# A change to a kernel

A Trainium2 kernel in raw Bass. Each change is traced through the code before it is run; then its result is given, and at the end why.

## The inputs

From the reference program:

~~~python
D_MODEL = 1024
BATCH = 1
SEQ = 256
DEPTH = 1
HEAD_DIM = 64
ROT_DIM = HEAD_DIM // 4
ROPE_THETA = 500000.0
NORM_EPS = 1e-6
NEG_INF = -1e30
BIG = 1e30
A_HEADS = 8
A_BLOCK = 256
A_TOPK = 3
A_QBLOCK = 64
B_HEADS = 8
B_KV_HEADS = 2
B_GROUP = B_HEADS // B_KV_HEADS
CMP_LEN = 32
CMP_STRIDE = 16
CMP_HIDDEN = 256
SLC_BLOCK = 64
SLC_TOPN = 16
WINDOW = 512
B_QBLOCK = 64
PEER_HEADS = 8
PEER_NKEYS = 128
PEER_N = PEER_NKEYS * PEER_NKEYS
PEER_QDIM = 256
PEER_HALF = PEER_QDIM // 2
PEER_TOPK = 16
PEER_CHUNK = 128
A_WIDTH = A_HEADS * HEAD_DIM
B_WIDTH = B_HEADS * HEAD_DIM
B_KV_WIDTH = B_KV_HEADS * HEAD_DIM
N_BRANCH = 2
IN_COLS = 3 * A_WIDTH + B_WIDTH + 6 * B_KV_WIDTH + 3 * B_HEADS + N_BRANCH * D_MODEL
DEPTH_2 = 2
N_MIXERS = 2
N_ATTN_LAYERS = (DEPTH_2 + 1) // 2
N_POOL_LAYERS = DEPTH_2 // 2
GRID_W = 64
EPS = 1e-6
N_HEADS = D_MODEL // HEAD_DIM
N_KV_HEADS = 4
GQA_GROUP = N_HEADS // N_KV_HEADS
Q_BLOCK = 128
ROPE_THETA_2 = 10000.0
ROPE_PAIRS = HEAD_DIM // 4
def setup_inputs(seed=0):
    out = dict(first_inputs(seed))
    for name, value in second_inputs(seed + 1).items():
        if name != "x":
            out[name + "_2"] = value
    return out
def setup_inputs(seed=0):
    import zlib
    import numpy as np
    out = dict(_drawn_inputs(seed))
    spreads = {}
    factors = {'b_merge': 2.994,
     'a_q_g': 4.592,
     'a_k_g': 3.921,
     'b_q_g': 3.898,
     'b_kc_g': 6.066,
     'b_ks_g': 5.519,
     'b_kw_g': 5.397,
     'cmp_pos_k': 4.72,
     'cmp_k_b1': 8.0,
     'cmp_k_b2': 8.0,
     'cmp_v_b1': 5.614,
     'cmp_v_b2': 3.386,
     'attn_norm_2': 4.946,
     'attn_q_gain_2': 8.0,
     'attn_k_gain_2': 7.574,
     'xattn_norm_2': 7.773,
     'mem_norm_2': 5.405,
     'ffn_conv_b_2': 3.004}
    for name, (base, spread) in spreads.items():
        noise = np.random.default_rng([zlib.crc32(name.encode()), seed]).standard_normal(out[name].shape)
        drawn = base * np.exp(spread * noise) if base else spread * noise
        out[name] = __import__('jax').numpy.asarray(drawn.astype(out[name].dtype))
    for name, factor in factors.items():
        out[name] = (out[name] * factor).astype(out[name].dtype)
    return out
~~~

## The kernel

This version passes the check below. Parts that the changes do not touch are left out, as marked.

~~~python
from contextlib import ExitStack
import numpy as np
import concourse.bass as bass
from concourse import mybir
F32 = mybir.dt.float32
F32R = mybir.dt.float32r
U32 = mybir.dt.uint32
BF16 = mybir.dt.bfloat16
ALU = mybir.AluOpType
ACT = mybir.ActivationFunctionType
AXX = mybir.AxisListType.X
P = 128
S = 256
T = S // P
D = 1024
KD = D // P
# ... lines 17 to 45 left out
N_CAND = sum(n * width for _, n, width in CAND_ROWS)
def weight_units():
# ... lines 48 to 54 left out
    for i in range(DEPTH2):
# ... lines 56 to 59 left out
        out += [("xq", i, c) for c in range(KD)] + [("xo", i, k) for k in range(KD)]
        if i == 0:
            out += [("xk", 1, c) for c in range(2, 4)]
        out += [("ffu", i, c) for c in range(2 * NF)] + [("ffd", i, k) for k in range(NF)]
# ... lines 64 to 72 left out
def bank_groups():
# ... lines 74 to 84 left out
    for hp in range(4):
        out += [(("pq", g), "a") for g in (2 * hp, 2 * hp + 1)] + [(("sc", m), "a") for m in (2 * hp, 2 * hp + 1)]
# ... lines 87 to 90 left out
    for i in range(DEPTH2):
# ... lines 92 to 98 left out
        out += [(("xq", i, g), "a") for g in range(4)] + [(("yx", i, h), "d") for h in range(X_HEADS)]
        out += [(("xk", 1, 1), "a")] if i == 0 else []
        out += [(("ffu", i, f), "d") for f in range(NF)]
    return out
GROUPS = bank_groups()
GROUP = {name: q for q, (name, _) in enumerate(GROUPS)}
RING = 4
def freed(q):
    who = GROUPS[q][1]
    return who, sum(1 for _, w in GROUPS[:q + 1] if w == who)
FILLED = {"attn": 0, "ffn0": 1, "x1": 3}
NORMS = ["norm1", "mem", "norm2", "attn", "x0", "ffn0", "pool", "x1", "ffn1", "final"]
TURNS = ["norm1", "norm2", "mem0", "mem1", "attn", "x0", "ffn0", "x1", "ffn1"]
GAINS_OF = TURNS + ["pool"]
WIDE = ["out", "xv0", "peer", "xv1", "wo", "xo0", "ffd0", "xo1", "ffd1"]
JOBS = {"ab": 0, "self": 24, "x0": 40, "x1": 44}
# ... lines 115 to 120 left out
SM = Columns()
IDENT, EPSC, GAINS, IOTA = SM.take(P), SM.take(1), SM.take(len(GAINS_OF) * KD), SM.take(NKEYS)
# ... lines 123 to 129 left out
def block_stack(nc: bass.Bass, x, mem, weights, expert_u, expert_v, small, layer1, band, wide_gains, out):
    with ExitStack() as ctx:
        def sb(name, shape, dt=F32):
            return ctx.enter_context(nc.sbuf_tensor(name, shape, dt))
        def sem(name):
            return ctx.enter_context(nc.semaphore(name))
        smalls = sb("smalls", [P, SM.at])
# ... lines 137 to 152 left out
        PS = [ctx.enter_context(nc.psum_tensor(f"bank{b}", [P, 512], F32)) for b in range(8)]
        ident = smalls[:, IDENT]
        iota = smalls[:, IOTA]
        eps = smalls[:, EPSC]
        gains = smalls[:, GAINS].rearrange("p (n k) -> p n k", k=KD)
        conv = smalls[:, CONV].rearrange("p (i f c) -> p i f c", i=DEPTH2, c=4)
        pkeys = smalls[:, PKEYS].rearrange("p (h n) -> p h n", h=2)
        rope1 = smalls[:, ROPE1].rearrange("p (c t j) -> p c t j", c=2, t=T)
        rope2 = smalls[:, ROPE2].rearrange("p (c t a j) -> p c t a j", c=2, t=T, a=2)
        def tensor(scope, name, *dims, dt=F32):
            return scope.enter_context(nc.sbuf_tensor(name, [P, *dims], dt))
# ... lines 164 to 177 left out
        H1 = mgate[:, 0:4, :, :].rearrange("p k b s -> p (k b s)").rearrange("p (t d) -> p t d", t=T)
# ... lines 179 to 223 left out
        Hp = tensor(choice, "Hp", T, D)
# ... lines 225 to 229 left out
        pq = area(pick, c, 16, S)
# ... lines 231 to 242 left out
        onehot16 = pq[:, :, :].rearrange("p a t -> p (a t)").bitcast(BF16).rearrange("p (j n) -> p j n", j=TOPK)
# ... lines 244 to 273 left out
        H2 = tensor(second, "H2", T, D)
# ... lines 275 to 338 left out
        norm_a, norm_d = sem("norm_hi_by_scalar"), sem("norm_lo_by_vector")
# ... lines 340 to 358 left out
        def bank(name):
            return PS[4 + GROUP[name] % RING]
        def wait_full(eng, name):
            eng.wait_ge(bank_full, sum(1 for n, _ in GROUPS[:GROUP[name] + 1] if n[0] not in ("ya", "yb", "y2", "pt2", "yx")))
# ... lines 363 to 396 left out
        def units_to(name):
            kind, at = name[0], name[1:]
            last = {
                "win": lambda: ("win", at[0], 3), "qkv": lambda: ("qkv", at[0], 3), "mg": lambda: ("mg", 2 * at[0] + 1),
                "hid": lambda: ("cmp", at[0], 3), "up": lambda: ("up", at[0]), "pq": lambda: ("wq", 2 * at[0] + 1),
                "xk": lambda: ("xk", at[0], 2 * at[1] + 1), "xq": lambda: ("xq", at[0], 2 * at[1] + 1),
                "ffu": lambda: ("ffu", at[0], 2 * at[1] + 1), "py": lambda: ("pool", 0),
# ... lines 404 to 406 left out
        def units_of_turn(name):
            first = {"norm1": ("win", 0, 0), "norm2": ("wq", 0), "attn": ("qkv", 0, 0), "x": ("xq",), "ffn": ("ffu",)}
# ... lines 409 to 465 left out
        def pair_bank(use, j):
            return PS[j % 2] if use == "ab" else PS[j % 4]
        def turned_bank(use, j):
            return PS[2 + j % 2] if use == "ab" else bank(("pt2", j % 2))
# ... lines 470 to 473 left out
        USES = {
            "ab": (list(a_jobs()) + list(b_jobs()), SMx, Pr, PT),
            "self": (list(self_jobs()), None, Pr2, PT2), "x0": (list(cross_jobs(0)), None, Pr2, PT2),
            "x1": (list(cross_jobs(1)), None, Pr2, PT2),
# ... lines 478 to 491 left out
        def _(sp):
# ... lines 493 to 504 left out
            sp.dma_start(smalls[:, SMALL1:], small[:, SMALL1:]).then_inc(in_more, 16)
# ... lines 506 to 510 left out
            def load_early(e):
                at, n, _ = early_raw(e)
# ... lines 513 to 516 left out
            for t in range(T):
                sp.wait_ge(wide_out, 4 * WIDE.index("xv0") + 2 * (t + 1))
                sp.dma_start(park[2][:, t * D:(t + 1) * D], Hp[:, t, :]).then_inc(v_parked[t], 16)
# ... lines 520 to 588 left out
            sp.dma_start(bandm[:, :, :], band).then_inc(in_band, 16)
            whole = len(UNITS) // RAW * RAW
            load_turns(n + 4 * RAW, whole)
            load_units(whole, len(UNITS))
            for t in range(T):
                for h in range(2):
                    sp.wait_ge(final_h, 2 * t + h + 1)
                    cols = slice(h * 512, (h + 1) * 512)
                    sp.dma_start(out[0, tok(t), cols], H2[:, t, cols]).then_inc(stored[2 * t + h], 16)
            for done in stored:
                sp.wait_ge(done, 16)
        @block.tensor
        def _(pe):
            state = {"frees": 0}
            def mm(out, lhsT, rhs, start, stop, **kw):
                ins = pe.matmul(out, lhsT, rhs, start=start, stop=stop, **kw)
                if state["frees"]:
                    ins.then_inc(w_freed, 1)
                    state["frees"] = 0
                return ins
            def mm3(out, left, right, start, stop, **kw):
                for n, (a, b) in enumerate(((0, 0), (0, 1), (1, 0))):
                    ins = mm(out, left(a), right(b), start and n == 0, stop and n == 2, **kw)
                return ins
            def weights_of(*name):
                u = UNIT[name]
                pe.wait_ge(*lo_made(u))
                state["frees"] = u not in (0, FIRST2)
                return lambda part: wsplit[:, u % NSPLIT, part, :]
            def tiles_of(w, **sizes):
                return lambda part: w(part).rearrange("p (k n) -> p k n", **sizes)
            def open_bank(name):
                q = GROUP[name]
# ... lines 622 to 637 stand in the diff
            def feature_tile(out, unit, src, fresh=None):
                w = tiles_of(weights_of(*unit), k=KD)
                for k in range(KD):
                    wait_turned(fresh, k)
                    ins = mm3(out, lambda a: w(a)[:, k, :], lambda b: src[:, b, k, :], k == 0, k == KD - 1)
                return ins
            def feature_groups(kind, units, groups, src, fresh=None):
                for g in groups:
                    b = open_bank(kind + (g,))
                    for c in range(2):
                        ins = feature_tile(b[:, c * S:(c + 1) * S], units + (2 * g + c,), src, fresh if g == c == 0 else None)
                    ins.then_inc(bank_full, 1)
            def token_major(kind, blocks, src, fresh, last_width=512):
                for n in range(blocks):
                    banks = [open_bank((kind, n, t)) for t in range(T)]
                    width = last_width if n == blocks - 1 else 512
                    for q in range(4):
                        w = tiles_of(weights_of(kind, n, q), k=2)
                        wait_turned(fresh if n == 0 else None, 2 * q + 1)
                        for t in range(T):
                            for k in range(2):
                                ins = mm3(banks[t][:, 0:width], lambda a: src[:, a, 2 * q + k, tok(t)],
                                          lambda b: w(b)[:, k, 0:width], q == k == 0, q == 3 and k == 1)
                            if q == 3:
                                ins.then_inc(bank_full, 1)
            def wide(name, unit, src, kt, ready):
                if WIDE.index(name):
                    wait_wide(pe, WIDE[WIDE.index(name) - 1])
                def products(k, w, t):
                    for h in range(2):
                        ins = mm3(PS[2 * t + h][:, :], lambda a: src[:, a, k, tok(t)],
                                  lambda b: w(b)[:, h * 512:(h + 1) * 512], k == 0, k == kt - 1)
                    return ins
# ... lines 671 to 685 left out
            def turn_compressed():
                pe.wait_ge(cmp_prob, 1)
                for m in range(4):
                    b = open_bank(("pct", m))
                    for s in range(2):
                        for t in range(T):
                            ins = pe.transpose(b[0:N_CMP, s * S + t * P:s * S + (t + 1) * P],
                                               scmp[:, (2 * m + s) * T + t, 0:N_CMP], ident)
                    ins.then_inc(bank_full, 1)
            def attention(use):
                jobs, _, Pb, Tb = USES[use]
                j0, n = JOBS[use], len(jobs)
                for step in range(n + 3):
                    if step < n:
# ... lines 700 to 702 left out
                        for t in range(T):
                            qs = job["q"](t)
                            for d, q in enumerate(qs):
                                ins = mm(PS[j % 2][:, t * S:(t + 1) * S], q, job["k"][d], d == 0, d == len(qs) - 1)
                        ins.then_inc(s_full, 1)
                    if 2 <= step <= n + 1:
# ... lines 709 to 712 left out
                        for kt, t, at in turned_blocks(use):
                            ins = pe.transpose(PS[2 + j % 2][:, at:at + P], Pb[:, j % 3, t, kt * P:(kt + 1) * P], ident)
                        ins.then_inc(t_full, 1)
                    if step >= 3:
                        job, j = jobs[step - 3], j0 + step - 3
                        b = open_bank(job["y"])
# ... lines 719 to 723 left out
            def attention_by_pairs(use):
                jobs, Sb, Pb, Tb = USES[use]
                j0, n = JOBS[use], len(jobs) // 2
                for step in range(n + 2):
# ... lines 728 to 734 left out
                            w = seen(use, t)
                            for i in range(2):
                                job = jobs[2 * step + i]
                                ins = mm(pair_bank(use, j + i)[:, t * S:t * S + w], job["q"](t), job["k"][:, 0:w], True, True)
                                if t == T - 1:
                                    ins.then_inc(s_full, 1)
                    if 1 <= step <= n:
                        for i in range(2):
                            j = j0 + 2 * (step - 1) + i
                            pe.wait_ge(s_prob, j + 1)
                            if step >= 2:
                                pe.wait_ge(t_out, j - 1)
                            for kt, t, at in turned_blocks(use):
                                ins = pe.transpose(turned_bank(use, j)[:, at:at + P], Pb[:, j % 4, t, kt * P:(kt + 1) * P], ident)
                            ins.then_inc(t_full, 1)
                    if step >= 2:
                        pair, j = jobs[2 * (step - 2):2 * (step - 1)], j0 + 2 * (step - 2)
                        if (use, step - 2) == ("ab", A_HEADS // 2):
                            turn_compressed()
                        if pair[0]["first"]:
                            b = open_bank(pair[0]["y"])
                        for job in pair:
                            if job["cmp"] is not None:
                                g, h = job["cmp"]
                                wait_freed(pe, ("pct", h // 2))
                                mm(b[job["rows"], 0:S], kvc[0:N_CMP, 1, g, :], pcT[0:N_CMP, h, :], True, False)
                        pe.wait_ge(t_out, j + 2)
                        products = value_products(use, pair[0])
                        for kt, at, width, to, start, stop in products:
                            for i, job in enumerate(pair):
                                first = job["first"] and job["cmp"] is None
                                last = job["y"][0] != "yb" or job["cmp"] is None
                                ins = mm(b[job["rows"], to:to + width], job["v"](kt), flat(Tb[:, (j + i) % 2, :, :])[:, at:at + width],
                                         first and start, last and stop)
# ... lines 769 to 775 stand in the diff
                wait_freed(pe, ("win", N_WIN - 1, 0))
                wait_freed(pe, ("win", N_WIN - 1, 1))
                for g in range(KV_HEADS):
                    for par in range(2):
                        for t in range(T):
                            ins = mm(b[HD * par:HD * par + HD, g * P + t * HD:g * P + (t + 1) * HD],
                                     projv[:, t, heads_v(at, g)], ident[:, par::2], True, True)
                ins.then_inc(bank_full, 1)
            def merge_gates(gs):
                for g in gs:
                    b = open_bank(("mg", g))
                    for c in range(2):
                        ins = feature_tile(b[:, c * S:(c + 1) * S], ("mg", 2 * g + c), HT)
                    ins.then_inc(bank_full, 1)
            merge_gates(range(4))
            pe.wait_ge(blocks_done, 2)
            for kv in range(2):
                b = open_bank(("hid", kv))
                for q in range(4):
                    w = tiles_of(weights_of("cmp", kv, q), k=4)
                    for kk in range(4):
                        k = 4 * q + kk
                        ins = mm3(b[0:2 * N_CMP, 0:CMP_HID], lambda a: blocksT[:, a, kv, k, :, :].rearrange("p g n -> p (g n)"),
                                  lambda c: w(c)[:, kk, :], k == 0, k == 15)
                ins.then_inc(bank_full, 1)
            merge_gates([4])
            pe.wait_ge(in_layer1, 16)
            for kv in range(2):
                b = open_bank(("hidT", kv))
                pe.wait_ge(cmp_gelu, kv + 1)
                for k in range(2):
                    ins = pe.transpose(b[:, k * 32:k * 32 + 2 * N_CMP], hid[0:2 * N_CMP, kv, k * P:(k + 1) * P],
                                       ident[0:2 * N_CMP, 0:2 * N_CMP])
                ins.then_inc(bank_full, 1)
            merge_gates([5])
            for kv in range(2):
                b = open_bank(("c2", kv))
# ... lines 813 to 819 left out
            b = open_bank(("kcT",))
            pe.wait_ge(cmp_key, 1)
            for g in range(KV_HEADS):
                ins = mm(b[HD * g:HD * g + HD, 0:N_CMP], kvc[0:N_CMP, 0, g, :], ident[0:N_CMP, 0:N_CMP], True, True)
            ins.then_inc(bank_full, 1)
            merge_gates([7])
            pe.wait_ge(head_done, 4)
            for m in range(7):
                b = open_bank(("qkt", m))
                for s in range(2):
                    for t in range(T):
                        ins = pe.transpose(b[:, s * S + t * P:s * S + (t + 1) * P],
                                           projq[:, t, (2 * m + s) * P:(2 * m + s + 1) * P], ident)
                ins.then_inc(bank_full, 1)
            wait_freed(pe, ("qkt", 3))
            wait_freed(pe, ("kcT",))
            for h in range(B_HEADS):
                g, r = h // 4, h % 4
                if r == 0:
                    b = open_bank(("scmp", g))
                for t in range(T):
                    ins = mm(b[:, (2 * r + t) * 16:(2 * r + t) * 16 + N_CMP], qkT[HD * g:HD * g + HD, 4 + r, tok(t)],
                             kcT[HD * g:HD * g + HD, 0:N_CMP], True, True)
                if r == 3:
                    ins.then_inc(bank_full, 1)
            wait_freed(pe, ("qkt", 6))
            attention_by_pairs("ab")
            wait_freed(pe, ("yb", 3))
            for f in range(KD):
                b = open_bank(("up", f))
                w = tiles_of(weights_of("up", f), k=8)
                for br in range(2):
                    for k in range(4):
                        ins = mm3(b[:, br * S:(br + 1) * S], lambda a: w(a)[:, 4 * br + k, :],
# ... lines 854 to 860 stand in the diff
                if t == 0:
                    feature_groups(("pq",), ("wq",), range(2 * hp, 2 * hp + 2), HT, "norm2")
                b = open_bank(("sc", m))
                wait_freed(pe, ("pq", 2 * hp + 1))
                for s in range(4):
                    ins = mm(b[:, s * P:(s + 1) * P], pq[:, 4 * hp + s, tok(t)], pkeys[:, s % 2, :], True, True)
                ins.then_inc(bank_full, 1)
                if m == 3:
                    pe.wait_ge(hT_made, 1)
                    turn("mem0", memN)
            feature_groups(("xk", 0), ("xk", 0), range(4), memT, "mem0")
            wide("xv0", ("xv", 0), memT, KD, lambda k: None)
            wait_wide(pe, "xv0")
            turn("mem1", memN)
            def early_step(e, k):
                at, n, turn_of = early_raw(e)
                if k == 0:
                    pe.wait_ge(early_landed[n], 16 * turn_of)
                    state["bank"] = open_bank(("ua", e))
                tokens = hT32 if e < BEFORE else hT32_moved
                ins = mm(state["bank"][:, 0:S], at[:, k * NKEYS:(k + 1) * NKEYS], tokens[:, k, :], k == 0, k == KD - 1)
                if k == KD - 1:
                    ins.then_inc(bank_full, 1)
            state["frees"] = True
            for e in range(BEFORE):
                for k in range(KD):
                    early_step(e, k)
            pe.wait_ge(ex_done, 1)
            for m in range(3):
                b = open_bank(("et", m))
                for t in range(T):
                    src = ex[:, m, t, :] if m < 2 else tvk[:, t, :, :].rearrange("p k h -> p (k h)")
                    ins = pe.transpose(b[:, tok(t)], src, ident)
                ins.then_inc(bank_full, 1)
            for g in range(S // 4):
                pe.wait_ge(hot_by_d, g + 1)
                if g >= 2:
                    pe.wait_ge(hot_out, g - 1)
                for j in range(4):
                    if j == 0:
                        pe.wait_ge(hot_by_a, g + 1)
                    if j == POOL_TOKEN:
                        pe.wait_ge(hot_by_p, g + 1)
                    ins = pe.matmul(PS[g % 2][:, j:512:4], hots[:, g % 2, 0, j, :], hots[:, g % 2, 1, j, :],
                                    start=True, stop=True)
                ins.then_inc(hot_full, 1)
                for n in range((EARLY - BEFORE - 1) * KD):
                    if n * (S // 4) // ((EARLY - BEFORE - 1) * KD) == g:
                        if n == 0:
                            pe.wait_ge(hT_moved, 1)
                        early_step(BEFORE + n // KD, n % KD)
            for k in range(KD):
                early_step(EARLY - 1, k)
            def times_u(e, s):
                pe.wait_ge(u_lo, e + (1 - EARLY))
                if not isinstance(e, int) or e >= EARLY + 2:
                    pe.wait_ge(a_gelu, e - (1 + EARLY))
                w = tiles_of(lambda part: wsplit[:, s, part, :], k=KD)
                for k in range(KD):
                    ins = mm3(PS[s][:, 0:S], lambda a: w(a)[:, k, :], lambda b: HT[:, b, k, :], k == 0, k == KD - 1)
                ins.then_inc(a_full, 1)
            def times_v(e, s, stop=False, start=False):
                pe.wait_ge(v_lo, e + 1)
                pe.wait_ge(a_w, e + (1 + BEGIN))
                for t in range(T):
                    if stop and t:
                        ins.then_inc(wide_done, 1)
                    for h in range(2):
# ... lines 929 to 934 stand in the diff
                times_v(e, e % 2, start=e == 0)
            pe.wait_ge(hot_out, S // 4)
            times_u(EARLY, 0)
            times_v(EARLY - 1, 1)
            times_v(EARLY, 0)
            times_u(EARLY + 1, 1)
            with pe.Fori(EARLY // 2 + 1, NKEYS // 2) as i:
                for s in range(2):
                    times_u(i * 2 + s, s)
                    times_v(i * 2 + (s - 1), 1 - s)
            times_v(NKEYS - 1, 1, stop=True)
            pe.wait_ge(in_memT, 64)
            def mem_key(g, c):
                if c == 0:
                    open_bank(("xk", 1, g))
                b = bank(("xk", 1, g))
                w = tiles_of(weights_of("xk", 1, 2 * g + c), k=KD)
                for k in range(KD):
                    ins = mm3(b[:, c * S:(c + 1) * S], lambda a: w(a)[:, k, :],
                              lambda p: oT[:, p, k, :] if g == 0 else (memk_hi, memk_lo)[p][:, k, :], k == 0, k == KD - 1)
                if c == 1:
                    ins.then_inc(bank_full, 1)
            pe.wait_ge(wide_out, 4 * WIDE.index("peer") + GROUP["xk", 1, 0] % RING + 1)
            mem_key(0, 0)
            turn("attn", H2)
            mem_key(0, 1)
            token_major("qkv", 3, HT, "attn")
            wide("xv1", ("xv", 1), oT, KD, lambda k: None)
            for m in range(5):
                b = open_bank(("qkt2", m))
                pe.wait_ge(head_done, 6 if m < 4 else 7)
                for s in range(2):
                    for t in range(T):
                        ins = pe.transpose(b[:, s * S + t * P:s * S + (t + 1) * P],
                                           qkv[:, t, (2 * m + s) * P:(2 * m + s + 1) * P], ident)
                ins.then_inc(bank_full, 1)
            wait_freed(pe, ("qkt2", 4))
            wait_wide(pe, "xv1")
            attention_by_pairs("self")
            wide("wo", ("wo",), oT, KD, lambda k: wait_freed(pe, ("y2", k)))
            for i in range(DEPTH2):
                if i:
                    mem_key(2, 0)
                    pe.wait_ge(norm_h, 2 * (NORMS.index("pool") + 1))
                    pe.wait_ge(in_band, 16)
                    for g in range(4):
                        if g == 2:
                            mem_key(2, 1)
                        b = open_bank(("pm", g))
                        for c in range(2):
                            for s in range(T):
                                at = (2 * g + c) * P
                                ins = mm(b[:, c * S:(c + 1) * S], H2[:, s, at:at + P], bandm[:, 2 * g + s, :], s == 0, s == 1)
                        ins.then_inc(bank_full, 1)
                    def maps(t, g2, w):
                        b = open_bank(("py", t, g2))
                        for u in range(2):
                            for c in range(2):
                                ct = 4 * g2 + 2 * u + c
                                at = (2 * u + c) * S
                                ins = mm3(b[:, u * S:(u + 1) * S], lambda a: oT[:, a, ct, tok(t)],
                                          lambda v: w(v)[:, at:at + S], c == 0, c == 1)
                        ins.then_inc(bank_full, 1)
                    for g2 in range(2):
                        w = weights_of("pool", g2)
                        pe.wait_ge(pool_lo, 4 * (g2 + 1))
# ... lines 1001 to 1007 stand in the diff
                wait_freed(pe, ("xq", i, 3))
                pe.wait_ge(in_kv, 16 * (i + 1))
                if i:
                    pe.wait_ge(in_k1, 16)
                attention(f"x{i}")
                wide(f"xo{i}", ("xo", i), oT, KD, lambda k: wait_freed(pe, ("yx", i, k // 2)))
# ... lines 1014 to 1020 stand in the diff
                wide(f"ffd{i}", ("ffd", i), ff, NF, lambda k: pe.wait_ge(conv_m, NF * i + k + 1))
        @block.gpsimd
        def _(pool):
            def lo_turn(i, n0, slots):
                for s in slots:
                    pool.wait_ge(w_hi, i * RAW + (s + 1))
                    pool.tensor_tensor(wsplit[:, s % NSPLIT, 1, :], sb_raw(n0 + s), f32(wsplit[:, s % NSPLIT, 0, :]),
                                       ALU.subtract).then_inc(lo_made(n0 + s)[0], 1)
            odd = range(1, RAW, 2)
            with pool.Fori(0, CHOICE // RAW) as i:
                lo_turn(i, 0, odd)
            with pool.Fori(CHOICE // RAW, FIRST2 // RAW) as i:
                lo_turn(i, CHOICE, range(RAW))
            wait_first_units_used(pool)
            wait_freed(pool, ("et", 2))
            for g in range(S // 4):
                if g >= 2:
                    pool.wait_ge(hot_full, g - 1)
                n = 4 * g + POOL_TOKEN
                pool.tensor_scalar(hots[:, g % 2, 1, POOL_TOKEN, :], iota, eT[:, 1, n:n + 1], eT[:, 2, n:n + 1],
                                   ALU.is_equal, ALU.mult).then_inc(hot_by_p, 1)
            def u_second_part(s):
                pool.tensor_tensor(wsplit[:, s, 1, :], raw0[:, s, :], f32(wsplit[:, s, 0, :]), ALU.subtract).then_inc(u_lo, 1)
            pool.wait_ge(u_lo, 1)
            for e in range(1, 4):
                pool.wait_ge(u_hi, e + 1)
                u_second_part(e % 2)
            pool.wait_ge(in_more, 16)
            for n in range(2):
                gain = smalls[:, HG2][:, n * HD:(n + 1) * HD].rearrange("p (a x j) -> p a x j", a=2, x=2)
                for w, (turned, x) in enumerate(((0, 0), (1, 1), (0, 1), (1, 0))):
                    ins = pool.tensor_tensor(ropeg[:, n, w, :, :, :], rope2[:, turned, :, :, :],
                                             gain[:, :, x, :].unsqueeze(1).to_broadcast([P, T, 2, 16]), ALU.mult)
            ins.then_inc(ropeg_made, 1)
# ... lines 1055 to 1063 left out
        def _(act):
# ... lines 1065 to 1079 left out
            def norm_sums(name, src, H, ready):
# ... lines 1081 to 1085 left out
                for t in range(T):
                    ready(t)
                    act.activation(H[:, t, :], src[:, t, :], ACT.Square, accum_out=stat[:, t:t + 1]).then_inc(norm_sq, 1)
# ... lines 1089 to 1093 left out
            def norm_out(name, dst):
                i, n = TURNS.index(name), GAINS_OF.index(name)
                for b in range(4):
                    act.wait_ge(norm_t, 4 * i + b + 1)
                    for c in (2 * b, 2 * b + 1):
                        act.activation(dst[:, 0, c, :], PS[b][:, (c % 2) * S:(c % 2 + 1) * S], ACT.Copy,
                                       scale=gains[:, n, c:c + 1]).then_inc(norm_a, 1)
# ... lines 1101 to 1113 left out
            def attention(use):
                jobs, _, Pb, Tb = USES[use]
                j0, n = JOBS[use], len(jobs)
                for step in range(n + 2):
                    if step < n:
# ... lines 1119 to 1122 left out
                        for t in range(T):
                            ins = act.activation(Pb[:, j % 3, t, :], PS[j % 2][:, t * S:(t + 1) * S], ACT.Exp, bias=att[:, 0, j % 4, t:t + 1],
                                                 scale=1.0, accum_out=att[:, 1, j % 4, t:t + 1])
                        ins.then_inc(s_exp, 1)
                    if step >= 2:
# ... lines 1128 to 1131 left out
                        act.activation(flat(Tb[:, j % 2, :, :]), PS[2 + j % 2][:, :], ACT.Copy).then_inc(t_out, 1)
# ... lines 1133 to 1165 left out
            act.dma_start(smalls[:, 0:SMALL1], small[:, 0:SMALL1]).then_inc(in_small, 16)
            act.wait_ge(in_small, 16)
            norm_sums("norm1", X1, H1, lambda t: act.wait_ge(in_x[t], 16))
            split_to(3)
            norm_out("norm1", HT)
# ... lines 1171 to 1181 left out
            def merge_gates(gs):
                for g in gs:
                    full(("mg", g))
                    for c in range(2):
                        n = 2 * g + c
                        ins = act.activation(mgate[:, n % KD, n // KD, :], bank(("mg", g))[:, c * S:(c + 1) * S],
                                             ACT.Sigmoid, bias=smalls[:, BMERGE][:, n:n + 1])
# ... lines 1189 to 1210 left out
            norm_sums("mem", memN, Hp, lambda t: act.wait_ge(in_mem, 16))
            split_to(units_to(("out",)) + 2)
            norm_sums("norm2", X1, Hp, after_wide("out"))
            split_to(units_to(("out",)) + 3)
            act.dma_start(park[0], X1[:, :, :].rearrange("p t d -> p (t d)")).then_inc(x_parked, 16)
            norm_out("norm2", HT)
            for c in range(KD):
                n = GAINS_OF.index("norm2")
                if c % 2 == 0:
                    act.wait_ge(norm_d, KD * TURNS.index("norm2") + c + 2)
                ins = act.activation(hT32[:, c, :], PS[c // 2][:, (c % 2) * S:(c % 2 + 1) * S], ACT.Copy, scale=gains[:, n, c:c + 1])
            ins.then_inc(hT_made, 1)
            for m in range(8):
# ... lines 1224 to 1226 left out
                if t == 0:
                    for g in (2 * hp, 2 * hp + 1):
                        copy_bank(("pq", g), pq[:, 2 * g:2 * g + 2, :])
# ... lines 1230 to 1235 left out
            for t in range(T):
                wait_wide_done(act, "xv0", t)
                for h in range(2):
                    act.activation(Hp[:, t, h * 512:(h + 1) * 512], PS[2 * t + h][:, :], ACT.Copy).then_inc(wide_out, 1)
# ... lines 1240 to 1268 left out
            for g in range(S // 4):
# ... lines 1270 to 1272 left out
                act.activation(gates[:, :, 4 * g:4 * g + 4], PS[g % 2][:, :].rearrange("p (i t) -> p i t", t=4),
# ... lines 1274 to 1279 left out
            def first_part(landed, turn, used, count, made, slot, src):
                act.wait_ge(landed, turn)
                act.wait_ge(used, count)
                act.activation(wsplit[:, slot, 0, :], src, ACT.Copy).then_inc(made, 1)
            def gelu(e, s):
                act.wait_ge(a_full, e + (1 - EARLY))
                act.wait_ge(a_w, e + (BEGIN - 1))
                act.activation(act_e[:, s, :], PS[s][:, 0:S], ACT.Gelu_apprx_tanh).then_inc(a_gelu, 1)
# ... lines 1288 to 1315 left out
            norm_sums("attn", X2, H2, after_wide("peer"))
# ... lines 1317 to 1325 left out
            for t in range(T):
                wait_wide_done(act, "xv1", t)
                for h in range(2):
                    act.activation(H2[:, t, h * 512:(h + 1) * 512], PS[2 * t + h][:, :], ACT.Copy).then_inc(wide_out, 1)
            wait_wide(act, "xv1")
            for t in range(T):
                act.dma_start(park[4][:, t * D:(t + 1) * D], H2[:, t, :]).then_inc(v_parked[t], 16)
# ... lines 1333 to 1339 left out
            for i in range(DEPTH2):
                if i:
                    norm_sums("pool", X2, H2, after_wide("ffd0"))
# ... lines 1343 to 1353 left out
                norm_sums(f"x{i}", X2, H2, (lambda t: act.wait_ge(pool_done, 3 + t)) if i else after_wide("wo"))
# ... lines 1355 to 1359 left out
                for g in range(4):
                    copy_bank(("xq", i, g), qxT[:, 2 * g:2 * g + 2, :], scale=X_HD ** -0.5)
                attention(f"x{i}")
                if i == 0:
                    act.wait_ge(y_full, JOBS["x1"])
# ... lines 1365 to 1369 left out
                norm_sums(f"ffn{i}", X2, H2, after_wide(f"xo{i}"))
                split_to(units_of_turn(f"ffn{i}"))
                norm_out(f"ffn{i}", HT)
                if i == 0:
                    copy_bank(("xk", 1, 1), kxT[:, 2:4, :])
                for f in range(NF + 1):
                    if f < NF:
                        full(("ffu", i, f))
                        if f >= 2:
                            act.wait_ge(conv_m, NF * i + f - 1)
                        for c in range(2):
                            w = conv[:, i, c * NF + f, :]
                            ins = act.activation(cv[:, f % 2, c, :], bank(("ffu", i, f))[:, c * S:(c + 1) * S], ACT.Identity,
                                                 bias=w[:, 3:4], scale=w[:, 1:2])
                        ins.then_inc(conv_a, 1)
                    if f:
                        act.wait_ge(conv_d, NF * i + f)
                        g = (f - 1) % 2
                        act.activation(cv[:, g, 0, :], cv[:, g, 0, :], ACT.Silu).then_inc(conv_s, 1)
                split_to(units_to(("ffd", i)) + 2)
            norm_sums("final", X2, H2, after_wide("ffd1"))
        @block.vector
        def _(dve):
            links, split, limit = [0], [0], [CHOICE]
            def split_to(u1):
                for u in range(split[0], min(u1, limit[0])):
                    if u % 2 == 0 or ALONE <= u < ALONE_END:
                        dve.wait_ge(w_hi, u + 1)
                        dve.tensor_tensor(wsplit[:, u % NSPLIT, 1, :], sb_raw(u), f32(wsplit[:, u % NSPLIT, 0, :]),
                                          ALU.subtract).then_inc(lo_made(u)[0], 1)
                    split[0] = u + 1
            def full(name):
                split_to(units_to(name) + 3)
                wait_full(dve, name)
            def link(ins):
                ins.then_inc(chain, 1)
                links[0] += 1
                dve.wait_ge(chain, links[0])
            def parts(hi, lo, src):
                link(dve.tensor_copy(hi, src))
                return dve.tensor_tensor(lo, src, f32(hi), ALU.subtract)
            def norm_scale(name, src, H):
                for t in range(T):
                    dve.wait_ge(norm_root, T * NORMS.index(name) + t + 1)
                    link(dve.reciprocal(stat[:, 4 + t:5 + t], stat[:, 2 + t:3 + t]))
                    dve.tensor_scalar(H[:, t, :], src[:, t, :], stat[:, 4 + t:5 + t], None, ALU.mult).then_inc(norm_h, 1)
            def norm_out(name, dst):
# ... lines 1417 to 1424 stand in the diff
            def copy_bank(name, dst, src):
                full(name)
                dve.tensor_copy(dst, src).then_inc(bank_freed["d"], 1)
            def wide_read(name, dst):
                if name == "ffd0":
                    split_to(units_to(split_word(name)))
                    dve.wait_ge(in_wide, 16)
                    for g in range(2):
                        u = UNIT["pool", g]
                        dve.wait_ge(w_landed[u % RAW], 16 * (u // RAW + 1))
                        w = sb_raw(u).rearrange("p (u c n) -> p u c n", u=2, c=2)
                        scale = wideg[:, 0, g * 512:(g + 1) * 512].rearrange("p (u n) -> p u n", u=2)
                        dve.tensor_tensor(w, w, scale.unsqueeze(2).to_broadcast([P, 2, 2, S]), ALU.mult).then_inc(pool_scaled, 1)
                split_to(units_to(split_word(name)) + 2)
                for t in range(T):
                    wait_wide_done(dve, name, t)
                    for h in range(2):
                        o = dst[:, t, h * 512:(h + 1) * 512]
                        dve.tensor_tensor(o, o, PS[2 * t + h][:, :], ALU.add).then_inc(wide_out, 1)
            def head_norm(k, hd, sq, st, kinds, rope, ahead):
                n = hd.shape[2] // HD
                hv = hd.rearrange("p t (h d) -> p t h d", d=HD)
                dve.wait_ge(head_sq, k + 1)
                dve.tensor_reduce(st[0], sq.rearrange("p t (h d) -> p t h d", d=HD), AXX, ALU.add).then_inc(head_sum, 1)
                split_to(ahead + 4)
                dve.wait_ge(head_root, k + 1)
                link(dve.reciprocal(st[2], st[1]))
                link(dve.tensor_tensor(hv, hv, st[2].unsqueeze(3).to_broadcast([P, T, n, HD]), ALU.mult))
                at = 0
                for m, gain in kinds:
                    v = hv[:, :, at:at + m, :]
                    ins = dve.tensor_tensor(v, v, gain.unsqueeze(1).unsqueeze(1).to_broadcast([P, T, m, HD]), ALU.mult)
                    at += m
# ... lines 1458 to 1460 left out
            def rotate(x1, x2, c, s, tmp):
                dve.tensor_tensor(tmp[0], x1, c, ALU.mult)
                dve.tensor_tensor(tmp[1], x2, s, ALU.mult)
                dve.tensor_tensor(tmp[2], x2, c, ALU.mult)
                link(dve.tensor_tensor(tmp[3], x1, s, ALU.mult))
                dve.tensor_tensor(x1, tmp[0], tmp[1], ALU.subtract)
# ... lines 1467 to 1471 left out
            def rotate_axial(hv, t, heads, kind, squared):
                h2 = hv[:, t, heads, :].rearrange("p h (a x j) -> p h a x j", a=2, x=2)
                x1, x2 = h2[:, :, :, 0, :], h2[:, :, :, 1, :]
# ... lines 1475 to 1477 left out
                dve.tensor_tensor(tmp[0], x1, c1, ALU.mult)
                dve.tensor_tensor(tmp[1], x2, s2, ALU.mult)
                dve.tensor_tensor(tmp[2], x2, c2, ALU.mult)
                link(dve.tensor_tensor(tmp[3], x1, s1, ALU.mult))
                dve.wait_ge(head_sq, squared)
                dve.tensor_tensor(x1, tmp[0], tmp[1], ALU.subtract)
# ... lines 1484 to 1525 left out
            def attention(use):
                jobs, _, Pb, Tb = USES[use]
                j0, n = JOBS[use], len(jobs)
                for step in range(n + 4):
                    if step < n:
# ... lines 1531 to 1534 left out
                        dve.tensor_reduce(att[:, 0, j % 4, :], PS[j % 2][:, :].rearrange("p (t n) -> p t n", t=T), AXX, ALU.max,
# ... lines 1536 to 1589 left out
            norm_scale("norm1", X1, H1)
            split_to(3)
            norm_out("norm1", HT)
            dve.wait_ge(in_more, 16)
            hg = smalls[:, HG1].rearrange("p (n d) -> p n d", n=5)
# ... lines 1595 to 1662 left out
            norm_scale("norm2", X1, Hp)
            norm_out("norm2", HT)
# ... lines 1665 to 1808 left out
            for t in range(T):
                wait_wide_done(dve, "peer", t)
                for h in range(2):
                    o = X2[:, t, h * 512:(h + 1) * 512]
                    dve.tensor_tensor(o, o, PS[4 + 2 * t + h][:, :], ALU.add).then_inc(wide_out, 1)
            wait_wide(dve, "peer")
            norm_scale("attn", X2, H2)
# ... lines 1816 to 1827 left out
            for i in range(DEPTH2):
                if i:
                    norm_scale("pool", X2, H2)
# ... lines 1831 to 1845 left out
                            dve.tensor_tensor(o, o, bank(("py", t, g2))[:, :], ALU.add).then_inc(pool_done, 1)
                            dve.wait_ge(pool_done, T * g2 + t + 1)
                            dve.sem_inc(bank_freed["d"], 1)
                norm_scale(f"x{i}", X2, H2)
                norm_out(f"x{i}", HT)
                split_to(units_to(("xq", i, 3)) + 3)
                attention(f"x{i}")
                wide_read(f"xo{i}", X2)
                norm_scale(f"ffn{i}", X2, H2)
                norm_out(f"ffn{i}", HT)
                for f in range(NF + 1):
                    if f < NF:
                        split_to(units_to(("ffu", i, f)) + 3)
                        dve.wait_ge(conv_a, NF * i + f + 1)
                        b = bank(("ffu", i, f))
# ... lines 1861 to 1880 left out
            for t in range(T):
                dve.wait_ge(norm_root, T * NORMS.index("final") + t + 1)
                link(dve.reciprocal(stat[:, 4 + t:5 + t], stat[:, 2 + t:3 + t]))
                for h in range(2):
                    cols = slice(h * 512, (h + 1) * 512)
                    dve.scalar_tensor_tensor(out=H2[:, t, cols], in0=X2[:, t, cols], scalar=stat[:, 4 + t:5 + t],
# ... lines 1887 to 1899 left out
def weight_arrays(a):
# ... lines 1901 to 1922 left out
    for i in range(DEPTH2):
        put(("xk", i), features(a["xattn_w_kv_2"][i][:, :D]))
        put(("xv", i), rows(a["xattn_w_kv_2"][i][:, D:], D, 1))
        put(("xq", i), features(a["xattn_w_q_2"][i]))
        put(("xo", i), rows(a["xattn_w_o_2"][i], D, 1))
        put(("ffu", i), features(a["ffn_w_up_2"][i].reshape(D, 2, NF, P).transpose(0, 2, 1, 3).reshape(D, 2 * D_FF)))
# ... lines 1929 to 1958 left out
def lay_out(a):
    rope1, rope2, causal, cmask, some, band = tables()
    units = weight_arrays(a)
    gain_of = {"norm1": a["norm1_g"][0], "norm2": a["norm2_g"][0], "attn": a["attn_norm_2"][0], "pool": a["pool_norm_2"][0]}
    for i in range(DEPTH2):
        gain_of.update({f"mem{i}": a["mem_norm_2"][i], f"x{i}": a["xattn_norm_2"][i], f"ffn{i}": a["ffn_norm_2"][i]})
# ... lines 1965 to 1998 left out
~~~

## The check

Each version is built for the chip and then run in the instruction-level simulator with its race detector on. The run must end, and the outputs must be finite and agree with the reference within bounds. A version can fail by a data race, a semaphore race, a deadlock, NaN or inf, wrong values, a read of memory that it has not written, or a refusal by the build. The simulator fills memory that was never written with NaN and refuses most reads of bytes that still belong to an earlier tile. The race detector takes semaphore waits and drains, with what follows from them, as order. Queue order serves between TensorE's matmuls and transposes, except in the row-tile case below; on another engine it does not order a compute instruction's write after an earlier compute instruction's read, whatever the distance. It also counts as data races, when nothing orders them, two engines on one PSUM bank and 32-partition quadrant, reads included; two matmuls from different row tiles of one tiling mode into one bank and quadrant; and two Pool instructions in which different Q7 cores both read or both write the same 16 partitions, the cores being counted from each operand's start partition. A wait on an engine's compute instruction covers its earlier compute instructions. Most reads of SBUF or PSUM bytes last written under another tensor's name are refused, padding included.

## Change 1, to the kernel above

~~~diff
--- before.py
+++ after.py
@@ -622,16 +622,21 @@
                 if q >= RING:
                     wait_freed(pe, GROUPS[q - RING][0])
                 return PS[4 + q % RING]
-            def turn(name, H):
+            def keep_busy(b, n):
+                for _ in range(n):
+                    pe.matmul(b[:, 0:P], ident, smalls[:, 0:P], start=True, stop=True)
+            def turn(name, H, b=None, fill=(0, 0, 0)):
                 for t in range(T):
+                    keep_busy(b, fill[t])
                     pe.wait_ge(norm_h, T * NORMS.index("mem" if name[:3] == "mem" else name) + t + 1)
-                    for b in range(4):
+                    for n in range(4):
                         for k in range(2):
-                            c = 2 * b + k
-                            ins = pe.transpose(PS[b][:, (k * T + t) * P:(k * T + t + 1) * P],
+                            c = 2 * n + k
+                            ins = pe.transpose(PS[n][:, (k * T + t) * P:(k * T + t + 1) * P],
                                                H[:, t, c * P:(c + 1) * P], ident)
                         if t == T - 1:
                             ins.then_inc(norm_t, 1)
+                keep_busy(b, fill[T])
             def wait_turned(name, k):
                 if name is not None:
                     pe.wait_ge(norm_d, KD * TURNS.index(name) + k + 1)
@@ -769,7 +774,7 @@
                                 if (kt, at) == products[-1][:2]:
                                     ins.then_inc(y_full, 1)
             pe.wait_ge(in_small, 16)
-            turn("norm1", H1)
+            turn("norm1", H1, PS[7], (5, 2, 0))
             token_major("win", N_WIN, HT, "norm1", PROJ - 512 * (N_WIN - 1))
             for kv, at in enumerate((KC, VC)):
                 b = open_bank(("win2", kv))
@@ -854,7 +859,7 @@
                                   lambda c: yT[:, c, br, k, :], k == 0, k == 3)
                 ins.then_inc(bank_full, 1)
             wide("out", ("out",), merged, KD, lambda k: pe.wait_ge(merged_done, k + 1))
-            turn("norm2", Hp)
+            turn("norm2", Hp, open_bank(("pq", 0)), (7, 3, 2))
             pe.wait_ge(in_more, 16)
             for m in range(8):
                 hp, t = m // 2, m % 2
@@ -929,6 +934,7 @@
                         ins = mm3(PS[4 + 2 * t + h][:, :], lambda a: wexp[:, s, a, tok(t)],
                                   lambda b: wsplit[:, 2 + s, b, h * 512:(h + 1) * 512], start, stop, skip_group_check=True)
                 ins.then_inc(wide_done if stop else a_v, 1)
+            keep_busy(PS[2], 7)
             wait_freed(pe, ("ua", EARLY - 1))
             pe.sem_inc(a_v, BEGIN)
             for e in range(EARLY - 1):
@@ -1001,7 +1007,10 @@
                         for t in range(T):
                             maps(t, g2, w)
                     mem_key(3, 0)
-                turn(f"x{i}", H2)
+                if i:
+                    turn("x1", H2)
+                else:
+                    turn("x0", H2, open_bank(("xq", 0, 0)), (7, 3, 2))
                 if i:
                     mem_key(3, 1)
                 feature_groups(("xq", i), ("xq", i), range(4), HT, f"x{i}")
@@ -1014,7 +1023,10 @@
                 if i == 0:
                     pe.wait_ge(in_memk, 32)
                     mem_key(1, 0)
-                turn(f"ffn{i}", H2)
+                if i:
+                    turn("ffn1", H2, open_bank(("ffu", 1, 0)), (7, 3, 2))
+                else:
+                    turn("ffn0", H2)
                 if i == 0:
                     mem_key(1, 1)
                 feature_groups(("ffu", i), ("ffu", i), range(NF), HT, f"ffn{i}")
@@ -1417,8 +1429,8 @@
                 split_to(units_of_turn(name))
                 i, n = TURNS.index(name), GAINS_OF.index(name)
                 for b in range(4):
-                    dve.wait_ge(norm_a, KD * i + 2 * b + 2)
                     for c in (2 * b, 2 * b + 1):
+                        dve.wait_ge(norm_a, KD * i + c + 1)
                         dve.scalar_tensor_tensor(out=dst[:, 1, c, :], in0=PS[b][:, (c % 2) * S:(c % 2 + 1) * S],
                                                  scalar=gains[:, n, c:c + 1], in1=f32(dst[:, 0, c, :]), op0=ALU.mult,
                                                  op1=ALU.subtract).then_inc(norm_d, 1)
~~~

### Trace

1. Hunks in order.
 (a) `keep_busy(b, n)` is new: n matmuls of `ident` by `smalls[:, 0:P]` into `b[:, 0:P]`, with no semaphore. `turn` gains `b` and `fill`, and its inner bank index becomes `n`.
 (b) `turn("norm1", ...)` fills `PS[7]` with 5, 2 and 0 matmuls.
 (c) `turn("norm2", ...)` fills the bank of `("pq", 0)` with 7, 3 and 2.
 (d) `keep_busy(PS[2], 7)` goes in before the expert loop.
 (e) `turn("x0", ...)` fills the bank of `("xq", 0, 0)`; x1 stays plain.
 (f) `turn("ffn1", ...)` fills the bank of `("ffu", 1, 0)`; ffn0 stays plain.
 (g) In the vector `norm_out`, the wait on `norm_a` moves inside the column loop. Its value changes from `KD * i + 2 * b + 2` to `KD * i + c + 1`.

2. Hunk (a), operands. `IDENT` is the first `SM.take(P)`, so `smalls[:, 0:P]` is the identity, assuming `Columns` starts at 0. ScalarE loads `smalls[:, 0:SMALL1]` and increments `in_small`, and PE runs `pe.wait_ge(in_small, 16)` before the first turn. Both operands are therefore written. The shapes are [128,128] by [128,128] into 128 fp32 columns, which is 512 bytes of one 2 KiB bank. That is legal.

3. Hunk (a), renaming. The loop formerly reused `b` for the bank number. It now uses `n`, with `c = 2 * n + k` and `PS[n]`. For n=0 this gives c=0,1 and for n=3 it gives c=6,7, as before. `b` is left as the fill bank, and `keep_busy(b, fill[T])` reads index 2 of a triple with T=2. With the default `b=None` every count is 0, so `b[:, 0:P]` is never evaluated. `norm_t` still gets one increment per bank at t=1, so four per turn.

4. Does a filler take the increment meant for a weight release? `mm` attaches `w_freed` when `state["frees"]` is set. `keep_busy` calls `pe.matmul` directly, so the state is left alone. The release stays on the next `mm`, as it did across the transposes.

5. Hunk (b). `PS[7]` belongs to the ring banks 4..7. Nothing printed has used it before norm1, since token_major comes later in the PE queue. The later group opens with its own `start`, and PE against PE is queue order without row tiles (K is 128 in both). No other engine reads bank 7 before a `bank_full` that follows.

6. Hunk (c). `open_bank(("pq", 0))` waits for the group four earlier to be freed and returns its bank. Could the earlier wait close a cycle? The `up` groups must already be consumed for `merged_done`, which `wide("out", ...)` awaited before this turn. The second call inside `feature_groups` repeats a monotone wait. The filler leaves nothing in the result, because the first `mm3` there has start true and overwrites columns 0..255. Columns 256..511 get their own start.

7. Hunks (e) and (f). `open_bank(("xq", 0, 0))` comes after `wide("wo", ...)`, which waited for the `y2` groups. `("ffu", 1, 0)` comes after `wide("xo1", ...)`, which waited for the `yx` groups. The releases rest on consumers that ran before the norms. Part of the group list between them is left out, so the exact predecessors cannot be named. Nothing printed shows a cycle.

8. Hunk (d). Bank 2 was last written by `turn("mem1", memN)` and read by the norm_out of both other engines. Are those reads finished? PE has since waited for `hot_by_a` and `hot_by_d` at g+1 = 64 on the two engines. Their increments must lie after mem1's norm_out for this to close, and those lines are left out. The expert loop's `PS[s]` uses only banks 0 and 1, and `times_v` uses 4..7, so no later reader of bank 2 is disturbed.

9. Hunk (g), first trip, name norm1, i=0. ScalarE does `act.wait_ge(norm_t, 4 * i + b + 1)` and then, for c=0 and c=1, an ACTIVATE reading `PS[0]` columns 0..255 and 256..511. Each is followed by `.then_inc(norm_a, 1)`, and no wait stands between the two. Old vector code at b=0 waited for `norm_a >= 2`, so both ScalarE reads of bank 0 had finished.

10. New vector code at b=0, c=0 waits for `norm_a >= 1`. That value is reached when the c=0 ACTIVATE completes. VectorE then reads `PS[0][:, 0:256]` in `scalar_tensor_tensor`. ScalarE's c=1 ACTIVATE reads `PS[0][:, 256:512]` and is next in its queue. Does anything order the two? ScalarE waits for no `norm_d` before c=1, and VectorE's wait covers only increment 1. Nothing orders them in either direction.

11. Do disjoint columns save this? Both operands span all 128 partitions, so all four quadrants of bank 0 are shared. The Trainium skill's page on PSUM says that any two of the three engines touching one bank and quadrant at once collide. It includes a ScalarE read with a VectorE read, and disjoint columns too. Per-address reasoning therefore does not help; the detector counts reads as well.

12. Middle trip, b=2, c=4: the wait is `norm_a >= 5`, while ACTIVATE 6 (c=5) still reads `PS[2]`. Last even trip, c=6: the wait is 7, while c=7 reads `PS[3]`. The odd trips, c=1 with wait 2 and c=7 with wait 8, are safe, since ScalarE has left the bank. Every turn that uses the function repeats the pattern, for example i=1 with waits 9, 10 and so on.

13. Do the values of `norm_d` still serve PE? `wait_turned` needs `KD * i + k + 1`, still one increment per c after the low part. The low part reads `dst[:, 0, c, :]`, written by ACTIVATE c, which the new wait covers. The SBUF dependence is correct, so the numbers would be right; only the shared bank is exposed.

14. Weighing. The fillers appear harmless, with bank 2 in step 8 resting partly on unseen lines. The moved wait leaves the VectorE read of each even column unordered against the ScalarE read of the odd column in the same bank. It first appears in norm1, near the start of the kernel, on every schedule, ahead of any other doubt. The forecast is a data race reported as a PSUM bank conflict on bank 0 between ScalarE and VectorE.

Verdict before the run: it fails with a data race (chance of passing: 4 in 100).

### Result

The version failed with a data race.

~~~text
PsumBankConflict: PSUM bank conflict (core 0): DVE READ(bank0) and the earlier Activation READ(bank0) both use PSUM bank 0, partitions 0-31, and nothing orders them: the earlier instruction is Activation instruction #11 and engine DVE is only synchronized with Activation instructions through #10.
Prior Instruction I-9128 : ACT Activation out=[dt.float32r@HT_set+256:[[4096, 128], [1, 256]]] in=[dt.float32@bank0_set+256:[[512, 128], [1, 256]], 0, dt.float32@smalls_set+130:[[1569, 128], [1, 1]], 0] func=ActivationFunctionType.Copy  update:S[norm_hi_by_scalar]++1
Current Instruction I-11633 : DVE TensorScalarPtr wait:S[norm_hi_by_scalar]>=1 out=[dt.float32r@HT_set+2048:[[4096, 128], [1, 256]]] in=[dt.float32@bank0_set:[[512, 128], [1, 256]], dt.float32@smalls_set+129:[[1569, 128], [1, 1]], dt.float32@HT_set:[[4096, 128], [1, 256]]] op0=AluOpType.mult reverse0=False op1=AluOpType.subtract reverse1=False apply_transpose=False is_tensor_scalar_addr=False is_scalar_tensor_tensor=True is_tensor_tensor_scan=False negate_second_output=False  update:S[norm_lo_by_vector]++1
~~~

## Trying a fix

Steps 10 and 11 found this fault. The message is their case at c=0: DVE holds `norm_hi_by_scalar` >= 1, so it covers Activation instruction #10, while #11 still reads `bank0` at +256. The repair makes each wait cover both ScalarE reads of the bank, in every turn.

~~~diff
--- before.py
+++ after.py
@@ -1430,6 +1430,6 @@
                 i, n = TURNS.index(name), GAINS_OF.index(name)
                 for b in range(4):
+                    dve.wait_ge(norm_a, KD * i + 2 * b + 2)
                     for c in (2 * b, 2 * b + 1):
-                        dve.wait_ge(norm_a, KD * i + c + 1)
                         dve.scalar_tensor_tensor(out=dst[:, 1, c, :], in0=PS[b][:, (c % 2) * S:(c % 2 + 1) * S],
                                                  scalar=gains[:, n, c:c + 1], in1=f32(dst[:, 0, c, :]), op0=ALU.mult,
~~~

With `norm_a` at `KD * i + 2 * b + 2`, both ACTIVATEs on `PS[b]` are complete before VectorE reads it, in every turn, and the counts of `norm_d` are unchanged. The fillers stay. What remains is whether their early `open_bank` calls, and the unguarded write to `PS[2]` before the expert loop, are ordered after the banks' last readers. The lines that decide this are partly left out, so a second race hidden by the first is the main risk. Chance of passing: 82 in 100.

The patched version passed the check.

The run confirms that the moved wait was the fault the check reported; the patched version was not run on a chip. The patch cures the fault by taking back hunk (g): VectorE's early start on each even column goes, and the fillers stay. The forecast's "unguarded write to `PS[2]`" is too strong: PE has by then passed its waits on `hot_by_d` and `hot_by_a`. With hunk (g) taken back, the patched version is the first kernel plus the fillers, so its run tested the fillers alone.

## Why change 1 failed

The deciding rule is that two engines may not use one PSUM bank and 32-partition quadrant unordered, reads and disjoint columns included. It comes from the Trainium skill's PSUM page and from the check. Before the change, one wait per bank, placed ahead of the column loop, covered both ScalarE reads.

A chip would be exposed too: the PSUM page measured two such reads raising `PSUM_COLLISION`, mostly with wrong data for the readers. The odd column follows at once in ScalarE's queue, so overlap is likely.

The trace in hindsight. Steps 9 to 11 decided it. Two steps overreach. Step 7 says the exact predecessors cannot be named, but the printed group list puts the `("yx", 1, h)` groups right before `("ffu", 1, 0)`. `JOBS` gives x0 the four jobs 40 to 43, so with likely four such groups `open_bank` there waits for `("yx", 1, 0)`. Step 13's "the numbers would be right" holds for the order of the data only: on a chip the PSUM page measured mostly wrong data for colliding readers. Step 2's assumption that `IDENT` starts at column 0 fits the message, where the gains begin at `smalls_set+129`, after 128 identity columns and one for `EPSC`. Steps 7 and 8 rested on left-out lines for the ring predecessor of `("xq", 0, 0)` and for the readers of bank 2 before the seven fillers. The patched version keeps all those fillers and passed, so for the check those doubts are settled.

To carry over. When a semaphore wait is split into finer steps so that a consumer starts earlier, check which other accesses the producer still has queued on the same PSUM bank and quadrant, reads and disjoint columns included, as well as whether the data it needs is ready.
